# A change to a kernel

A Trainium2 kernel in raw Bass. Each change is traced through the code before it is run; then its result is given, and at the end why.

## The inputs

From the reference program:

~~~python
D_MODEL = 2048
BATCH = 1
SEQ = 256
DEPTH = 1
SSM_GROUP = 16
SSM_WIDTH = D_MODEL // 2
SSM_GROUPS = SSM_WIDTH // SSM_GROUP
SSM_STATE = 64
DT_MIN = 0.001
DT_MAX = 0.1
N_HEADS = 16
QK_NOPE = 128
QK_ROPE = 64
V_HEAD = 128
Q_LORA = 512
KV_LORA = 512
ROPE_THETA = 10000.0
BLOCK_Q = 128
N_BRANCHES = 2
GATE_WIDTH = N_BRANCHES * D_MODEL
IN_WIDTH = SSM_WIDTH + Q_LORA + KV_LORA + QK_ROPE + GATE_WIDTH
D_FF = -(-8 * D_MODEL // (3 * 256)) * 256
DEEPNORM_ALPHA = (2.0 * DEPTH) ** 0.25
DEEPNORM_BETA = (8.0 * DEPTH) ** -0.25
LN_EPS = 1e-5
RMS_EPS = 1e-6
kernel_name = "hybrid_s5_mla_gated_deepnorm"
~~~

The reference program's inputs, by name, type and shape:

~~~text
x: float32 [1, 256, 2048]
positions: int32 [1, 256]
w_in: float32 [1, 2048, 6208]
ssm_lambda_re: float32 [1, 64, 64]
ssm_lambda_im: float32 [1, 64, 64]
ssm_log_dt: float32 [1, 64]
ssm_b_re: float32 [1, 64, 64, 16]
ssm_b_im: float32 [1, 64, 64, 16]
ssm_c_re: float32 [1, 64, 16, 64]
ssm_c_im: float32 [1, 64, 16, 64]
ssm_d: float32 [1, 64, 16]
w_glu: float32 [1, 1024, 4096]
q_norm_g: float32 [1, 512]
w_uq: float32 [1, 512, 3072]
kv_norm_g: float32 [1, 512]
w_ukv: float32 [1, 512, 4096]
w_out: float32 [1, 2048, 2048]
ln1_g: float32 [1, 2048]
ln1_b: float32 [1, 2048]
w_ffn_gate: float32 [1, 2048, 5632]
w_ffn_up: float32 [1, 2048, 5632]
w_ffn_down: float32 [1, 5632, 2048]
ln2_g: float32 [1, 2048]
ln2_b: float32 [1, 2048]
~~~

## The kernel

This version passes the check below. Parts that the changes do not touch are left out, as marked.

~~~python
from contextlib import ExitStack
import numpy as np
import concourse.bass as bass
from concourse import mybir
P = 128
TOK = 256
D = 2048
SSM_W, LORA, ROPE, HEADS = 1024, 512, 64, 16
GROUP, STATE = 16, 64
D_FF = 5632
ALPHA = 2.0 ** 0.25
LN_EPS, RMS_EPS = 1e-5, 1e-6
SM_SCALE = 1.0 / (192.0 ** 0.5)
KT = D // P
FT = D_FF // P
# ... lines 16 to 18 left out
RING = 4
HG = HEADS // 4
# ... lines 21 to 23 left out
PT = PAIRS // HG
# ... lines 25 to 27 left out
HEAD_PER, HEAD_HOLE = 24, 5
GLU0 = HEAD0 + HEAD_PER * HG
GLU_PER = 4
OUT0 = GLU0 + GLU_PER * 8
OUT_PER = 8
FFN0 = OUT0 + OUT_PER * 4
FFN_PER, FFN_TURNS = 8, FT // 2
DOWN0 = FFN0 + FFN_PER * FFN_TURNS
DOWN_PER = 22
HEAD_REAL = HEAD_PER - 1
D_HEAD0 = HEAD0 - FRONT_HOLES
D_GLU0 = D_HEAD0 + HEAD_REAL * HG
D_OUT0 = D_GLU0 + 32
D_FFN0 = D_OUT0 + 32
D_DOWN0 = D_FFN0 + FFN_PER * FFN_TURNS
C_ID, C_MASK, C_T, C_ONES, C_INVF, C_HALFPI, C_RMSEPS, C_LNEPS = 0, 128, 384, 640, 768, 769, 770, 771
C_N = 772
P_CG, P_D, P_G1, P_B1 = 0, 8, 16, 32
P_N = 48
# ... lines 47 to 50 left out
NEG = -1.0e30
F32 = mybir.dt.float32
F32R = mybir.dt.float32r
I32 = mybir.dt.int32
ALU = mybir.AluOpType
ACT = mybir.ActivationFunctionType
POOL_HEAD = (10, 13, 16, 19)
DVE_HEAD = tuple(k for k in range(HEAD_PER) if k != HEAD_HOLE and k not in POOL_HEAD)
# ... lines 59 to 66 stand in the diff
DVE_HEAD_STEPS = 63
DVE_GLU_STEPS = 2
DVE_OUT_STEPS = 2
class Steps:
    def __init__(self, eng, sem):
        self.eng, self.sem, self.base, self.n = eng, sem, 0, 0
    def __call__(self, ins):
        ins.then_inc(self.sem, 1)
        self.n += 1
    def wait(self):
        self.eng.wait_ge(self.sem, self.base + self.n)
# ... lines 78 to 83 left out
def build(nc, slabs, x, pos, consts, cols, ssm, ssm_b, ssm_c, ln_rows, out):
    with ExitStack() as ctx:
        def sem(name):
            return ctx.enter_context(nc.semaphore(name))
# ... lines 88 to 95 left out
        col = at("col", o, [P, P_N]); o += 192
        stats = at("stats", o, [P, 2, 4, 6]); o += 192
        moments = at("moments", o, [P, 2, 2]); o += 32
        rstd = at("rstd", o, [P, 2]); o += 32
# ... lines 100 to 102 left out
        xT = at("xT", a0, [P, KT, 2, TOK], F32R)
        rows = at("rows", a0, [P, 2, D])
        gb = at("gb", a0 + 16384, [P, 2, D])
# ... lines 106 to 113 left out
        mixT = at("mixT", a1, [P, KT, 2, TOK], F32R)
        hT = at("hT", a1, [P, KT, 2, TOK], F32R)
        a2 = a1 + 32768
        kmat = at("kmat", a2, [P, PT, P])
        tmp = at("tmp", a2, [P, 4, TOK])
# ... lines 119 to 121 left out
        mla = at("mla", o, [P, KT, TOK])
        xrow = at("xrow", o, [P, 2, D]); o += 16384
        gate = at("gate", o, [P, KT, TOK]); o += 16384
# ... lines 125 to 146 left out
        assert o <= a3 + FT * 2 * TOK * 4 and a3 + FT * 2 * TOK * 4 + 4 * PAIRS <= nc.sbuf_usable_end
        bpar = at("bpar", a1, [P, 2, PAIRS, GROUP])
        bprod = at("bprod", a1 + 4096, [P, 4, PAIRS * GROUP])
        posi = at("posi", a2, [P, TOK], I32)
        ang = at("ang", a2 + 1024, [P, 3, TOK])
        squares = at("squares", a1 + 24576, [P, 8, TOK])
        rinv = at("rinv", a2, [P, 2, TOK])
# ... lines 154 to 160 stand in the diff
        raw_ready = [sem(f"raw_ready{s}") for s in range(RING)]
        hi_ready, lo_dve, lo_pool, slab_used = sem("hi_ready"), sem("lo_dve"), sem("lo_pool"), sem("slab_used")
        half_done, row_free = sem("half_done"), sem("row_free")
        tile_free = [sem(f"tile_free{b}") for b in range(2)]
        rope_read, glu_a_read = sem("rope_read"), sem("glu_a_read")
        in_x = [sem(f"in_x{n}") for n in range(4)]
        in_ident, in_cst, in_ssm, in_small, in_rows, in_gb = sem("in_ident"), sem("in_cst"), sem("in_ssm"), sem("in_small"), sem("in_rows"), sem("in_gb")
        out_stored = sem("out_stored")
        dve_step, act_step = sem("dve_step"), sem("act_step")
        xt_psum, xt_hi, xt_lo = sem("xt_psum"), sem("xt_hi"), sem("xt_lo")
        ssm_exp, ssm_phase, ssm_trig = sem("ssm_exp"), sem("ssm_phase"), sem("ssm_trig")
        rope_phase, rope_trig = sem("rope_phase"), sem("rope_trig")
        sq_ready, ss_psum, rms_root, c_ready, c_hi, c_lo = (sem(n) for n in (
            "sq_ready", "ss_psum", "rms_root", "c_ready", "c_hi", "c_lo"))
        phase_ready, trig_ready, bu_psum, rotated, states_ready = (
            sem(n) for n in ("phase_ready", "trig_ready", "bu_psum", "rotated", "states_ready"))
        pad_zero, u_zero, c_zero, k_zero, in_u, in_d, in_y = (sem(n) for n in (
            "pad_zero", "u_zero", "c_zero", "k_zero", "in_u", "in_d", "in_y"))
        b_base, c_base, b_powers, c_powers, wt_psum, wb_ready, k_psum, k_ready, y_psum, y_ready = (sem(n) for n in (
            "b_base", "c_base", "b_powers", "c_powers", "wt_psum", "wb_ready", "k_psum", "k_ready", "y_psum", "y_ready"))
        qk_ready, scores, max_ready, exp_done, prob_ready, pt_psum, pt_copied = (
            sem(n) for n in ("qk_ready", "scores", "max_ready", "exp_done", "prob_ready",
                             "pt_psum", "pt_copied"))
        o_psum, o_read, v_ready = sem("o_psum"), sem("o_read"), sem("v_ready")
# ... lines 185 to 192 stand in the diff
            "shift_ready", "out_normed", "out_scaled", "out_ready_pool"))
        def blocks(a):
            return a[:].rearrange("p c n (b g x) -> p c n b g x", b=STEP, g=2)
        block = ctx.enter_context(nc.Block())
        @block.sync
        def _(sy):
            def load(at_dram, s, done, count):
                sy.wait_ge(done, count)
                sy.dma_start(raw[:, s:s + 1, :], slabs[bass.ds(at_dram, 1)].rearrange("a p n -> p a n")
                             ).then_inc(raw_ready[s], 16)
            def skip(s, done, count):
                sy.wait_ge(done, count)
                sy.sem_inc(raw_ready[s], 16)
            def late(v):
                return lo_dve, v - RING - GLU0 + LO_GLU + 1
            x_v = x.rearrange("(t p) d -> p t d", p=P)
            def load_x(n):
                cut = slice(n * 512, (n + 1) * 512)
                sy.dma_start(xrow[:, :, cut], x_v[:, :, cut]).then_inc(in_x[n], 16)
            def first_slab(s):
                sy.dma_start(raw[:, s:s + 1, :], slabs[s:s + 1].rearrange("a p n -> p a n")
                             ).then_inc(raw_ready[s], 16)
            sy.dma_start(cst[:, 0:P], consts[:, 0:P]).then_inc(in_ident, 16)
# ... lines 216 to 221 left out
            sy.dma_start(sp[:, 0:3, :], ssm).then_inc(in_ssm, 16)
            sy.dma_start(cst[:, P:C_N], consts[:, P:C_N]).then_inc(in_cst, 16)
            first_slab(2)
            first_slab(3)
            load(4, 0, lo_dve, 1)
            load(5, 1, lo_dve, 2)
            sy.dma_start(bpar[:], ssm_b).then_inc(in_small, 16)
            load(6, 2, lo_dve, 3)
            sy.dma_start(cP[:], ssm_c).then_inc(in_small, 16)
            sy.dma_start(col[:], cols).then_inc(in_small, 16)
            sy.dma_start(posi[:], pos.to_broadcast([P, TOK])).then_inc(in_small, 16)
            for b in range(STEP):
                for q in range(4):
                    sy.dma_start(d4[32 * b:32 * b + 32, q, :], cols[32 * q:32 * q + 32, P_D:P_D + UT]).then_inc(in_d, 16)
            load(7, 3, lo_dve, 4)
            with sy.Fori(2, FRONT_TURNS - 1) as i:
                for k in range(FRONT_PER):
                    load(i * FRONT_PER + k, k, lo_dve, i * FRONT_PER + k - (RING - 1))
            for k in range(FRONT_PER):
                v = (FRONT_TURNS - 1) * FRONT_PER + k
                if k < FRONT_PER - FRONT_HOLES:
                    load(v, k, lo_dve, v - (RING - 1))
                else:
                    skip(k, lo_dve, v - (RING - 1))
# ... lines 246 to 249 left out
            def spread_u(n):
                if n == 0:
                    sy.wait_ge(u_zero, 2)
                    for e in range(2):
                        sy.wait_ge(tile_free[e], FREE0[e])
                for b, q in pieces(n):
                    j = (b + 1) % STEP
                    sy.dma_start(u4[32 * b:32 * b + 32, q:PAIRS:4, shift(b):shift(b) + NC],
                                 ustage[32 * q:32 * q + 32, :, j, :]).then_inc(in_u, 16)
            def gather_y(m0, m1, n):
                if n == 0:
                    sy.wait_ge(bu_psum, HG)
                    sy.wait_ge(y_ready, m1 + 1)
                for b, q in pieces(n):
                    j = (b + 1) % STEP
                    sy.dma_start(yb[32 * q:32 * q + 32, m0:m1, j, :],
                                 u4[32 * b:32 * b + 32, 4 * m0 + q:4 * m1:4, shift(b):shift(b) + NC]).then_inc(in_y, 16)
            def head_loads(i, spread=False, gather=False):
                for k in range(HEAD_PER):
                    before = k - RING - (RING if k - RING == HEAD_HOLE else 0)
                    if before < 0:
                        done, count = lo_dve, i * N_DVE + (LO_HEAD + before + 1)
                    elif before in POOL_HEAD:
                        done, count = lo_pool, i * N_POOL + (POOL_HEAD.index(before) + 1)
                    else:
                        done, count = lo_dve, i * N_DVE + (LO_HEAD + DVE_HEAD.index(before) + 1)
                    if k == HEAD_HOLE:
                        skip(k % RING, done, count)
                    else:
                        load(i * HEAD_REAL + D_HEAD0 + k - (k > HEAD_HOLE), k % RING, done, count)
                    if spread and k in U_AT:
                        spread_u(U_AT.index(k))
                    if gather and k in Y_AT:
                        gather_y(0, UT - 2, Y_AT.index(k))
            head_loads(0, spread=True)
            with sy.Fori(1, HG - 1) as i:
                head_loads(i)
            head_loads(HG - 1, gather=True)
            def rows_in(i):
                sy.wait_ge(slab_used, GLU0)
                sy.dma_start(rows[:, :, bass.ds(i * 512, 512)],
                             x_v[:, :, bass.ds(i * 512, 512)]).then_inc(in_rows, 16)
            for k in range(8):
                load(D_GLU0 + k, k % RING, *late(GLU0 + k))
# ... lines 294 to 297 left out
            with sy.Fori(2, 4) as i:
                for k in range(4):
                    load(i * 4 + D_GLU0 + k, k, *late(i * 4 + GLU0 + k))
                rows_in(i)
            with sy.Fori(0, 4) as i:
                for k in range(4):
                    load(i * 4 + (D_GLU0 + 16) + k, k, *late(i * 4 + (GLU0 + 16) + k))
                sy.dma_start(gb[:, :, bass.ds(i * 512, 512)],
                             ln_rows[0:1, :, bass.ds(i * 512, 512)].to_broadcast([P, 2, 512])).then_inc(in_gb, 16)
            with sy.Fori(0, 8) as i:
# ... lines 308 to 329 stand in the diff
            for t, (c0, c1, c2) in enumerate(OUT_CUT):
                sy.wait_ge(out_ready, 2 * t + 1)
                store(t, c0, c1)
                if t == 0:
                    sy.wait_ge(out_ready, 2)
                    store(0, c1, c2)
                sy.wait_ge(out_ready_pool, t + 1)
                store(t, c2, D)
            sy.wait_ge(out_ready, 4)
            store(1, c1, c2)
            sy.wait_ge(out_stored, 6 * 16)
        def low_part(eng, unit, v, s, done, empty_after=0):
# ... lines 342 to 352 stand in the diff
                nc.gpsimd.memset(u4[:, :, c:c + 1], 0.0).then_inc(u_zero, 1)
            nc.gpsimd.memset(ca[:], 0.0).then_inc(c_zero, 1)
            nc.gpsimd.memset(wpad[:], 0.0).then_inc(pad_zero, 1)
            for i in range(HG):
                if i:
                    po.wait_ge(y_psum, i)
# ... lines 359 to 378 stand in the diff
                po.wait_ge(out_normed, t + 1)
                nc.gpsimd.tensor_tensor(rows[:, t, c2:], rows[:, t, c2:], gb[:, 0, c2:], ALU.mult).then_inc(out_scaled, 1)
                po.wait_ge(out_scaled, t + 1)
                nc.gpsimd.tensor_tensor(rows[:, t, c2:], rows[:, t, c2:], gb[:, 1, c2:], ALU.add).then_inc(out_ready_pool, 1)
        @block.scalar
        def _(ac):
            st = Steps(ac, act_step)
            def high(i, start, per, k, hole=(), empty=0):
                if k % per in hole:
                    return
                s = (start + k) % RING
                v = i * per + (start + k)
                if isinstance(i, int) and i == 0 and start + k < RING:
                    ac.wait_ge(raw_ready[s], 16)
                else:
                    ac.wait_ge(raw_ready[s], i * (16 * per // RING) + 16 * ((start + k) // RING + 1))
                    ac.wait_ge(slab_used, v - (RING - 1))
                while (k + 1 + empty) % per in hole:
                    empty += 1
                nc.scalar.activation(whi[:, s, :], raw[:, s, :], ACT.Copy).then_inc(hi_ready, 1 + empty)
            for k in range(8):
# ... lines 400 to 402 left out
                if k == 3:
                    high(0, 0, FRONT_PER, 0)
            for k in (1, 2, 3):
                high(0, 0, FRONT_PER, k)
# ... lines 407 to 409 left out
            def front_copy(i, e, slot):
                ac.wait_ge(slab_used, i * 4 + 2 * e + 2)
                nc.scalar.activation(zT[:, bass.ds(slot, 1), :], ps[:, e:e + 1, 0:TOK], ACT.Copy).then_inc(tile_free[e], 1)
            def u_copy(m):
                e = (m + 1) % 2
                ac.wait_ge(slab_used, 2 * m + 20)
                nc.scalar.activation(ustage[:, m, :, :].rearrange("p j k -> p k j"),
                                     ps[:, e, 0:TOK].rearrange("p (k j) -> p k j", j=STEP), ACT.Copy).then_inc(tile_free[e], 1)
            high(0, FRONT0, FRONT_PER, RING)
            high(0, FRONT0, FRONT_PER, RING + 1)
# ... lines 420 to 422 left out
            high(0, FRONT0, FRONT_PER, RING + 2)
            ac.wait_ge(ssm_phase, 2)
            nc.scalar.activation(sp[:, 5, :], theta[:, 0:PAIRS], ACT.Sin, scale=TWO_PI).then_inc(ssm_trig, 1)
            st(nc.scalar.activation(sp[:, 6, :], theta[:, 0:PAIRS], ACT.Abs))
            st.wait()
            nc.scalar.activation(sp[:, 6, :], sp[:, 6, :], ACT.Sin, scale=-TWO_PI,
                                 bias=cst[:, C_HALFPI:C_HALFPI + 1]).then_inc(ssm_trig, 1)
            high(0, FRONT0, FRONT_PER, RING + 3)
            front_copy(0, 1, 1)
            with ac.Fori(1, 4) as i:
# ... lines 433 to 440 left out
            nc.scalar.activation(ropecs[:, 0, :], ropecs[:, 0, :], ACT.Sin, scale=-1.0,
                                 bias=cst[:, C_HALFPI:C_HALFPI + 1]).then_inc(rope_trig, 1)
# ... lines 443 to 454 left out
            for n in range(2):
                ac.wait_ge(ss_psum, n + 1)
                nc.scalar.activation(rinv[:, n, :], ps[:, SC + n, 0:TOK], ACT.Sqrt, scale=1.0 / LORA,
                                     bias=cst[:, C_RMSEPS:C_RMSEPS + 1]).then_inc(rms_root, 1)
# ... lines 459 to 477 left out
            def trig(n, part):
                if part == 0:
                    ac.wait_ge(phase_ready, n + 1)
                    nc.scalar.activation(sinT[:], cosT[:], ACT.Sin, scale=TWO_PI).then_inc(trig_ready, 1)
# ... lines 482 to 485 left out
                nc.scalar.activation(cosT[:], cosT[:], ACT.Sin, scale=-TWO_PI,
                                     bias=cst[:, C_HALFPI:C_HALFPI + 1]).then_inc(trig_ready, 1)
# ... lines 488 to 490 left out
            def y_high(m):
                ac.wait_ge(y_act, 1 if m < UT - 2 else 2)
                ac.wait_ge(y_psum, HG)
                nc.scalar.activation(yT[:, m, 0, :].rearrange("p (k j) -> p j k", j=STEP), yb[:, m], ACT.Copy).then_inc(y_hi, 1)
            def head_turn(i, last=False):
                def hp(k):
                    high(i, HEAD0, HEAD_PER, k, (HEAD_HOLE,))
                def latent(k, to, h):
                    if h % 2 == 0:
                        ac.wait_ge(half_done, i * 6 + (k + h // 2 + 1))
                    else:
                        ac.wait_ge(slab_used, i * HEAD_PER + (HEAD0 + k + h // 2 + 1))
# ... lines 503 to 509 left out
                def tanh_gate(g):
                    ac.wait_ge(slab_used, i * HEAD_PER + (HEAD0 + 10 + 2 * g))
# ... lines 512 to 514 left out
                    nc.scalar.activation(to, ps[:, g % 2:g % 2 + 1, 0:TOK], ACT.Tanh, scale=0.5).then_inc(tile_free[g % 2], 1)
# ... lines 516 to 518 left out
                def base():
                    ac.wait_ge(pad_zero, i + 1)
                    for g in range(2):
                        half = slice(64 * g, 64 * g + 64)
                        nc.scalar.activation(blocks(wpad)[half, :, :, STEP - 1, g, :],
                                             bbar[half, :, bass.ds(i * PT, PT), :], ACT.Copy).then_inc(b_base, 1)
                    ac.wait_ge(c_zero, 1)
                    for g in range(2):
                        half = slice(64 * g, 64 * g + 64)
                        nc.scalar.activation(blocks(ca)[half, :, :, STEP - 1, g, :].rearrange("p c n x -> p n c x"),
                                             cP[half, bass.ds(i * PT, PT), :, :], ACT.Copy).then_inc(c_base, 1)
# ... lines 530 to 545 left out
                def values_out():
                    for t in range(2):
                        if t == 0:
                            ac.wait_ge(half_done, i * 6 + 6)
                        else:
                            ac.wait_ge(slab_used, i * HEAD_PER + HEAD0 + 8)
# ... lines 552 to 589 left out
            with ac.Fori(0, HG - 1) as i:
                head_turn(i)
            head_turn(HG - 1, last=True)
# ... lines 593 to 595 left out
            def glu_high(i, k):
                high(i, GLU0, GLU_PER, k + RING)
            def gate_tanh(i, e):
                ac.wait_ge(slab_used, i * GLU_PER + (GLU0 + 2 * e + 2))
                nc.scalar.activation(tmpB[:, e, :], ps[:, 2 * e + 1, 0:TOK], ACT.Tanh, scale=0.5).then_inc(glu_tanh, 1)
            def mix_high(kt, e):
                ac.wait_ge(mix_sum, kt + 1)
                nc.scalar.activation(mixT[:, bass.ds(kt, 1), 0, :], tmpB[:, 4 + e:5 + e, :], ACT.Copy, scale=0.5).then_inc(mix_hi, 1)
            def glu_turn(i, first):
                if not first:
# ... lines 606 to 614 left out
            with ac.Fori(1, 8) as i:
                glu_turn(i, False)
            mix_high(KT - 1, 1)
            def norm_root(t, count):
                ac.wait_ge(var_ready, count)
                nc.scalar.activation(rstd[:, t:t + 1], moments[:, t, 1:2], ACT.Sqrt, bias=cst[:, C_LNEPS:C_LNEPS + 1]
                                     ).then_inc(root_ready, 1)
            def first_root():
                nc.scalar.activation(start[:, 5:6], cst[:, C_ONES:C_ONES + 1], ACT.Sqrt)
            with ac.Fori(0, 3) as i:
                for k in range(OUT_PER):
                    high(i, OUT0, OUT_PER, k + RING)
            for k in range(RING):
                high(3, OUT0, OUT_PER, k + RING)
            first_root()
            norm_root(0, 1)
# ... lines 631 to 646 stand in the diff
                    high(i, FFN0, FFN_PER, 4 * e + 3 + RING)
                    ac.wait_ge(ffn_prod, i * 2 + e + 1)
                    nc.scalar.activation(act[:, bass.ds(i * 2 + e, 1), 0, :], tmp[:, 3:4, :], ACT.Copy).then_inc(act_hi, 1)
            ffn_turn(0, True)
            with ac.Fori(1, FFN_TURNS) as i:
                ffn_turn(i, False)
            with ac.Fori(0, DOWN_PER - 1) as i:
                for k in range(4):
                    high(i, DOWN0, 4, k + RING)
            first_root()
            for t in range(2):
# ... lines 658 to 660 left out
                nc.scalar.activation(rows[:, t, c2:], rows[:, t, c2:], ACT.Identity, bias=sm[:, t:t + 1],
                                     scale=rstd[:, t:t + 1]).then_inc(out_normed, 1)
        @block.tensor
        def _(pe):
            mm = nc.tensor.matmul
            def head_low(i, k):
                if k in POOL_HEAD:
                    pe.wait_ge(lo_pool, i * N_POOL + (POOL_HEAD.index(k) + 1))
                else:
# ... lines 670 to 677 stand in the diff
                for n, kt in enumerate(kts):
                    hi = whi[:, s, (b + n) * P:(b + n + 1) * P]
                    lo = wlo[:, s, (b + n) * P:(b + n + 1) * P]
                    mm(ps[:, bank, 0:TOK], hi, src[:, kt, 0, :], start=(first and n == 0), stop=False)
                    mm(ps[:, bank, 0:TOK], hi, src[:, kt, 1, :], start=False, stop=False)
                    ins = mm(ps[:, bank, 0:TOK], lo, src[:, kt, 0, :], start=False,
                             stop=(last and n == len(kts) - 1))
                return ins
            def feature_tile(bank, s, b, src, kts, first, last):
                for n, kt in enumerate(kts):
                    hi = whi[:, s, (b + n) * P:(b + n + 1) * P]
                    lo = wlo[:, s, (b + n) * P:(b + n + 1) * P]
                    mm(ps[:, bank, :], hi, src[:, kt].rearrange("p a t -> p (a t)"),
                       start=(first and n == 0), stop=False)
                    done = last and n == len(kts) - 1
                    ins = mm(ps[:, bank, TOK:512], lo, src[:, kt, 0, :], start=False, stop=done)
                return ins
            def row_tile(bank, s, t, src, kts, first, last):
                for n, kt in enumerate(kts):
                    hi, lo = whi[:, s, n * 512:(n + 1) * 512], wlo[:, s, n * 512:(n + 1) * 512]
                    xh, xl = src[:, kt, 0, t * P:(t + 1) * P], src[:, kt, 1, t * P:(t + 1) * P]
                    mm(ps[:, bank, :], xh, hi, start=(first and n == 0), stop=False)
# ... lines 700 to 713 left out
            def front_half(i, e, h, empty_after=0):
                pe.wait_ge(lo_dve, i * 4 + (2 * e + h + 1))
                fold_tile(e, 2 * e + h, 0, xT, range(8 * h, 8 * h + 8), h == 0, h == 1
                          ).then_inc(slab_used, 1 + empty_after)
# ... lines 718 to 729 left out
            with pe.Fori(1, 6) as i:
# ... lines 731 to 742 left out
            with pe.Fori(0, HG) as i:
# ... lines 744 to 746 left out
                def latent_tiles(k, n0, n_tiles, src0, extra=0):
# ... lines 748 to 753 left out
                    ins.then_inc(slab_used, 1 + extra)
# ... lines 755 to 820 left out
                def gate_half(n):
# ... lines 822 to 828 left out
                    ins.then_inc(slab_used, 1)
# ... lines 830 to 838 left out
                for h in range(2):
# ... lines 840 to 844 left out
                    ins.then_inc(slab_used, 1)
# ... lines 846 to 858 left out
            for half in (0, 1):
                for e in range(2):
                    if half == 0:
                        pe.wait_ge(tile_free[e], HG * HEAD_TILES + FREE0[e])
                        late_low(GLU0 + e)
# ... lines 864 to 866 left out
                    if half == 1:
                        ins.then_inc(slab_used, 1)
            def glu_tile(i, e):
                late_low(i * GLU_PER + (GLU0 + e))
                fold_tile(e, e, 0, yT, range(UT), True, True).then_inc(slab_used, 1)
            pe.wait_ge(rotated, HG + 1)
            glu_tile(0, 2)
            glu_tile(0, 3)
            with pe.Fori(1, 8) as i:
# ... lines 876 to 878 left out
            def panel(src, src_ready, n_slabs, slot0, v, low, m):
                def part(k, t):
                    if t == 0:
                        pe.wait_ge(src_ready, 2 * k + 2)
                        low(v + k)
                    if k == 0:
                        row_bank(m + t)
                    ins = row_tile(t, (slot0 + k) % RING, t, src, (2 * k, 2 * k + 1), k == 0, k == n_slabs - 1)
                    if t == 0 and k == n_slabs - 1:
                        ins.then_inc(half_done, 1)
                    if t == 1:
                        ins.then_inc(slab_used, 1)
                for k in range(n_slabs - RING):
                    part(k, 0)
                    part(k, 1)
                for t in range(2):
                    for k in range(n_slabs - RING, n_slabs):
                        part(k, t)
            pe.wait_ge(glu_a_read, KT - 1)
            pe.wait_ge(glu_tanh, KT - 1)
            with pe.Fori(0, 4) as i:
                panel(mixT, mix_lo, OUT_PER, 0, i * OUT_PER + OUT0, late_low, i * 2)
            def turn_h(k, t):
                for a in range(2):
                    ins = nc.tensor.transpose(ps[:, 2 + k % 6, a * TOK + t * P:a * TOK + (t + 1) * P],
                                              rows[:, t, (2 * k + a) * P:(2 * k + a + 1) * P], ident)
                if t == 1:
# ... lines 906 to 915 stand in the diff
                h, n = k // 8, k % 8
# ... lines 917 to 940 stand in the diff
            with pe.Fori(1, FFN_TURNS) as i:
# ... lines 942 to 948 stand in the diff
            st = Steps(ve, dve_step)
            V = nc.vector
            def front_low(v):
                low_part(ve, V, v, v % RING, lo_dve, FRONT_HOLES if v == HEAD0 - FRONT_HOLES - 1 else 0)
            for k in range(8):
                ve.wait_ge(xt_hi, k + 1)
                V.tensor_tensor(xT[:, 2 * k:2 * k + 2, 1, :], ps[:, 2 + k % 6, :].rearrange("p (a t) -> p a t", a=2),
                                xT[:, 2 * k:2 * k + 2, 0, :].bitcast(F32), ALU.subtract).then_inc(xt_lo, 1)
# ... lines 957 to 962 left out
            def s5_angle():
# ... lines 964 to 967 left out
                st(V.tensor_scalar(w[1], w[0], MAGIC, None, ALU.add)); st.wait()
                st(V.tensor_scalar(w[1], w[1], MAGIC, None, ALU.subtract)); st.wait()
                V.tensor_tensor(theta[:, 0:PAIRS], w[0], w[1], ALU.subtract).then_inc(ssm_phase, 1)
                st(V.tensor_tensor(w[2], re, re, ALU.mult))
                st(V.tensor_tensor(w[3], im, im, ALU.mult)); st.wait()
                st(V.tensor_tensor(w[2], w[2], w[3], ALU.add)); st.wait()
                st(V.reciprocal(w[2], w[2]))
            def s5_coefficient():
# ... lines 976 to 979 left out
                st(V.tensor_scalar(cs, aR, -1.0, None, ALU.add))
# ... lines 981 to 983 left out
                st(V.tensor_tensor(w[0], w[0], w[1], ALU.add))
                st(V.tensor_tensor(w[4], sn, re, ALU.mult))
                st(V.tensor_tensor(w[3], cs, im, ALU.mult)); st.wait()
                st(V.tensor_tensor(w[1], w[4], w[3], ALU.subtract))
                st(V.tensor_tensor(w[0], w[0], w[2], ALU.mult)); st.wait()
                st(V.tensor_tensor(w[1], w[1], w[2], ALU.mult))
            def s5_powers():
# ... lines 991 to 998 left out
                st(V.tensor_tensor(bR, t[0], t[1], ALU.subtract))
# ... lines 1000 to 1010 left out
                st(V.tensor_scalar(t[0], theta[:], MAGIC, None, ALU.add)); st.wait()
                st(V.tensor_scalar(t[0], t[0], MAGIC, None, ALU.subtract)); st.wait()
# ... lines 1013 to 1028 left out
            def rope_angle():
                st(V.tensor_copy(ang[:, 0, :], posi[:])); st.wait()
                st(V.tensor_scalar(ang[:, 0, :], ang[:, 0, :], cst[:, C_INVF:C_INVF + 1], None, ALU.mult)); st.wait()
                st(V.tensor_scalar(ang[:, 1, :], ang[:, 0, :], INV_2PI, MAGIC, ALU.mult, ALU.add)); st.wait()
                st(V.tensor_scalar(ang[:, 1, :], ang[:, 1, :], MAGIC, None, ALU.subtract)); st.wait()
                for part in (PI_A, PI_B, PI_C):
                    st(V.scalar_tensor_tensor(ang[:, 0, :], ang[:, 1, :], -part, ang[:, 0, :], ALU.mult, ALU.add)); st.wait()
# ... lines 1036 to 1044 left out
            ve.wait_ge(slab_used, 18)
# ... lines 1046 to 1067 left out
            for n in range(2):
                for m in range(CT * n, CT * n + CT):
                    ve.wait_ge(c_hi, m + 1)
                    V.tensor_tensor(cT[:, m, 1, :], zT[:, m, :], cT[:, m, 0, :].bitcast(F32), ALU.subtract).then_inc(c_lo, 1)
# ... lines 1072 to 1083 left out
            with ve.Fori(0, HG) as i:
# ... lines 1085 to 1118 left out
                def phases():
# ... lines 1120 to 1123 left out
                    st(V.tensor_scalar(sinT[:], cosT[:], MAGIC, None, ALU.add)); st.wait()
                    st(V.tensor_scalar(sinT[:], sinT[:], MAGIC, None, ALU.subtract)); st.wait()
                    V.tensor_tensor(cosT[:], cosT[:], sinT[:], ALU.subtract).then_inc(phase_ready, 1)
# ... lines 1127 to 1149 left out
                def turn_forward():
# ... lines 1151 to 1157 left out
                    V.tensor_tensor(xR, prod[:, 0], prod[:, 2], ALU.subtract).then_inc(states_ready, 1)
                    V.tensor_tensor(xI, states[:, 0], states[:, 1], ALU.add).then_inc(states_ready, 1)
                def y_out():
# ... lines 1161 to 1167 left out
                    for r, off in parts:
                        u_ = u4[r, bass.ds(i * PT, PT), off:off + NC]
                        V.tensor_tensor(u_, u_, of_pairs(ps[r, YP, :]), ALU.add).then_inc(y_ready, 1)
                def softmax_max(h):
# ... lines 1172 to 1175 left out
                    st(V.tensor_tensor_reduce(prob[:, P:384], ps[:, SC, P:384], cst[:, C_MASK:C_MASK + 2 * P], 1.0,
                                              NEG, ALU.add, ALU.max, sm[:, 1:2])); st.wait()
# ... lines 1178 to 1183 left out
                def rotate():
                    ve.wait_ge(half_done, i * 6 + 5)
                    ve.wait_ge(slab_used, i * HEAD_PER + (HEAD0 + 5))
# ... lines 1187 to 1203 left out
                def head_out(h):
# ... lines 1205 to 1207 left out
                    V.scalar_tensor_tensor(g_, g_, 1.0, ps[:, OP, 0:TOK], ALU.add, ALU.mult).then_inc(o_read, 1)
# ... lines 1209 to 1253 left out
            for m in range(UT):
                ve.wait_ge(y_hi, m + 1)
                V.tensor_tensor(yT[:, m, 1, :].rearrange("p (k j) -> p j k", j=STEP), yb[:, m],
                                yT[:, m, 0, :].rearrange("p (k j) -> p j k", j=STEP).bitcast(F32), ALU.subtract).then_inc(y_lo, 1)
            def mix(kt, e):
# ... lines 1259 to 1262 left out
                st(V.scalar_tensor_tensor(tmpB[:, 3:4, :], gate[:, bass.ds(kt, 1), :], 1.0, tmpB[:, 2:3, :],
                                          ALU.add, ALU.mult)); st.wait()
                V.scalar_tensor_tensor(tmpB[:, 4 + e:5 + e, :], tmpB[:, 3:4, :], 0.5, mla[:, bass.ds(kt, 1), :],
                                       ALU.mult, ALU.add).then_inc(mix_sum, 1)
# ... lines 1267 to 1271 left out
            def late_low(v, s):
                low_part(ve, V, v, s, lo_dve)
            def glu_turn(i, first):
                def glu_low(k):
                    late_low(i * GLU_PER + (GLU0 + k), k % RING)
                if not first:
                    mix(i * 2 - 1, 1)
                glu_low(2)
                if not first:
# ... lines 1281 to 1289 left out
            with ve.Fori(1, 8) as i:
# ... lines 1291 to 1293 left out
            mix(KT - 1, 1)
            late_low(OUT0 + 2, 2)
            mix_low(KT - 1, 1)
            late_low(OUT0 + 3, 3)
            def residual(n, t, m, half, v_last):
                if t == 0:
                    ve.wait_ge(half_done, half + 1)
                else:
                    ve.wait_ge(slab_used, v_last + 1)
                r_ = rows[:, t, bass.ds(n * 512, 512)]
                V.scalar_tensor_tensor(r_, r_, ALPHA, ps[:, t, :], ALU.mult, ALU.add).then_inc(row_free, 1)
                ve.wait_ge(row_free, m + (t + 3))
                st(V.bn_stats(stats[:, t, bass.ds(n, 1), :].rearrange("p a b -> p (a b)"), r_))
            def statistics(t):
                st.wait()
                V.bn_aggr(moments[:, t, :], stats[:, t, :, :].rearrange("p a b -> p (a b)")).then_inc(var_ready, 1)
            def inverse_root(t, count):
                ve.wait_ge(root_ready, count)
                st(V.reciprocal(rstd[:, t:t + 1], rstd[:, t:t + 1])); st.wait()
            ve.wait_ge(in_rows, 64)
            def out_low(i, k):
                late_low(i * OUT_PER + (OUT0 + RING + k), k % RING)
            def out_residual(i, t):
                residual(i, t, i * 2, i + 6 * HG, i * OUT_PER + OUT0 + OUT_PER - 1)
            with ve.Fori(0, 3) as i:
                st.enter(i, DVE_OUT_STEPS)
                for k in range(RING):
                    out_low(i, k)
                out_residual(i, 0)
                out_low(i, 4)
                out_low(i, 5)
                out_residual(i, 1)
                out_low(i, 6)
                out_low(i, 7)
# ... lines 1328 to 1358 stand in the diff
                    V.tensor_reduce(out_, ps[:, bank, :].rearrange("p (a t) -> p t a", a=2), mybir.AxisListType.X, ALU.add
                                    ).then_inc(row_free, 1)
                for e in range(2):
# ... lines 1362 to 1373 stand in the diff
                    ve.wait_ge(row_free, i * 4 + (12 + 2 * e))
                    ve.wait_ge(ffn_silu, n + 1)
                    V.tensor_tensor(tmp[:, 3, :], tmp[:, 1, :], tmp[:, 2, :], ALU.mult).then_inc(ffn_prod, 1)
                    ve.wait_ge(act_hi, n + 1)
# ... lines 1378 to 1387 stand in the diff
                residual(n, t, n * 2 + (8 + 2 * FT), n + 6 * HG + 4, n * DOWN_PER + DOWN0 + DOWN_PER - 1)
            for n in range(4):
                for k in range(RING, DOWN_PER):
                    down_low(n, k)
                if n < 3:
                    down_residual(n, 0)
                    down_low(n + 1, 0)
                    down_low(n + 1, 1)
# ... lines 1396 to 1398 left out
            for t in range(2):
# ... lines 1400 to 1402 left out
                if t == 0:
                    ve.wait_ge(in_gb, 80)
                V.scalar_tensor_tensor(sm[:, t:t + 1], moments[:, t, 0:1], -1.0, rstd[:, t:t + 1], ALU.mult, ALU.mult
                                       ).then_inc(shift_ready, 1)
                for c0, c1 in zip(OUT_CUT[t], OUT_CUT[t][1:]):
                    r_ = rows[:, t, c0:c1]
                    st(V.scalar_tensor_tensor(r_, r_, moments[:, t, 0:1], gb[:, 0, c0:c1], ALU.subtract, ALU.mult)); st.wait()
                    V.scalar_tensor_tensor(r_, r_, rstd[:, t:t + 1], gb[:, 1, c0:c1], ALU.mult, ALU.add).then_inc(out_ready, 1)
# ... lines 1411 to 1419 left out
def pack_slabs(w_in, w_uq, w_ukv, w_glu, w_out, w_gate, w_up, w_down):
# ... lines 1421 to 1429 left out
    for g in range(HG):
# ... lines 1431 to 1492 left out
~~~

## The check

Each version is built for the chip and then run in the instruction-level simulator with its race detector on. The run must end, and the outputs must be finite and agree with the reference within bounds. A version can fail by a data race, a semaphore race, a deadlock, NaN or inf, wrong values, a read of memory that it has not written, or a refusal by the build. The simulator fills memory that was never written with NaN and refuses most reads of bytes that still belong to an earlier tile.

## Change 1, to the kernel above

~~~diff
--- before.py
+++ after.py
@@ -59,8 +59,6 @@
 N_DVE, N_POOL = len(DVE_HEAD), len(POOL_HEAD)
 LO_HEAD = HEAD0
 LO_GLU = LO_HEAD + HG * N_DVE
-LO_FFN = LO_GLU + FFN0 - GLU0
-POOL_FFN = HG * N_POOL
 HEAD_TILES = 8
 FREE0 = (9, 8)
 U_AT, Y_AT = (4, 6, 7, 8, 9), (13, 14, 15, 16, 17)
@@ -154,7 +152,6 @@
         theta = at("theta", a3 + FT * 2 * TOK * 4, [P, PAIRS])
         ps = ctx.enter_context(nc.psum_tensor("ps", [P, 8, 512], F32))
         GEMM, BU, YP, SC, TP, OP = 0, 2, 4, 5, 6, 7
-        H_POOL = (9, 11, 13)
         OUT_CUT = ((0, 512, 1024), (0, 768, 1536))
         ident = cst[:, C_ID:C_ID + P]
         tvals = cst[:, C_T:C_T + TOK]
@@ -185,8 +182,8 @@
         y_act, y_hi, y_lo = sem("y_act"), sem("y_hi"), sem("y_lo")
         glu_tanh, mix_sum, mix_hi, mix_lo = (sem(n) for n in (
             "glu_tanh", "mix_sum", "mix_hi", "mix_lo"))
-        var_ready, root_ready, normed, h_psum, h_f32, h_hi, h_lo, h_lo_pool, h_rows = (sem(n) for n in (
-            "var_ready", "root_ready", "normed", "h_psum", "h_f32", "h_hi", "h_lo", "h_lo_pool", "h_rows"))
+        var_ready, root_ready, normed, h_psum, h_dve, h_act, h_hi, h_lo, h_rows = (sem(n) for n in (
+            "var_ready", "root_ready", "normed", "h_psum", "h_dve", "h_act", "h_hi", "h_lo", "h_rows"))
         ffn_silu, ffn_prod, act_hi, act_lo, out_ready = (sem(n) for n in (
             "ffn_silu", "ffn_prod", "act_hi", "act_lo", "out_ready"))
         shift_ready, out_normed, out_scaled, out_ready_pool = (sem(n) for n in (
@@ -308,22 +305,18 @@
                 for k in range(4):
                     load(i * 4 + D_OUT0 + k, k, *late(i * 4 + OUT0 + k))
             for k in range(RING):
-                load(D_FFN0 + k, k, *late(FFN0 + k))
+                load(D_FFN0 + (0, 2, 1, 3)[k], k, *late(FFN0 + k))
             for k in range(RING):
-                load(D_FFN0 + RING + k, k, lo_pool, POOL_FFN + k + 1)
-            for k in range(RING):
-                load(D_FFN0 + 2 * RING + k, k, lo_pool, POOL_FFN + RING + k + 1)
-            for k in range(RING):
-                load(D_FFN0 + 3 * RING + k, k, lo_dve, LO_FFN + k + 1)
-            with sy.Fori(2, FFN_TURNS) as i:
+                load(D_FFN0 + RING + k, k, *late(FFN0 + RING + k))
+            with sy.Fori(1, FFN_TURNS) as i:
                 for k in range(FFN_PER):
-                    load(i * FFN_PER + D_FFN0 + k, k % RING, lo_dve, i * FFN_PER + LO_FFN + k - 3 * RING + 1)
-            sy.wait_ge(h_rows, 4)
+                    load(i * FFN_PER + (D_FFN0 + k), k % RING, *late(i * FFN_PER + (FFN0 + k)))
+            sy.wait_ge(h_rows, 16)
             sy.dma_start(gb[:], ln_rows[1:2].rearrange("a b n -> a (b n)").to_broadcast([P, 2 * D])
                          .rearrange("p (b n) -> p b n", b=2)).then_inc(in_gb, 16)
             with sy.Fori(0, DOWN_PER) as i:
                 for k in range(4):
-                    load(i * 4 + D_DOWN0 + k, k, lo_dve, i * 4 + (DOWN0 - FFN0 + LO_FFN) + k - 3 * RING + 1)
+                    load(i * 4 + D_DOWN0 + k, k, *late(i * 4 + (DOWN0 + k)))
             out_v = out.rearrange("(t p) d -> p t d", p=P)
             def store(t, c0, c1):
                 sy.dma_start(out_v[:, t, c0:c1], rows[:, t, c0:c1]).then_inc(out_stored, 16)
@@ -342,11 +335,6 @@
             eng.wait_ge(hi_ready, v + 1)
             unit.tensor_tensor(wlo[:, s, :], raw[:, s, :], whi[:, s, :].bitcast(F32), ALU.subtract
                                ).then_inc(done, 1 + empty_after)
-        def wait_h_low(eng, k):
-            if k in H_POOL:
-                eng.wait_ge(h_lo_pool, H_POOL.index(k) + 1)
-            else:
-                eng.wait_ge(h_lo, k + 1 - sum(j < k for j in H_POOL))
         @block.gpsimd
         def _(po):
             for c in (0, NC):
@@ -359,20 +347,6 @@
                     nc.gpsimd.memset(wpad[:], 0.0).then_inc(pad_zero, 1)
                 for k in POOL_HEAD:
                     low_part(po, nc.gpsimd, i * HEAD_PER + HEAD0 + k, k % RING, lo_pool)
-            for k in range(RING):
-                low_part(po, nc.gpsimd, FFN0 + k, k, lo_pool)
-            for k in H_POOL:
-                po.wait_ge(h_hi, k + 1)
-                nc.gpsimd.tensor_tensor(hT[:, k, 1, :], tmp[:, k % 4, :], hT[:, k, 0, :].bitcast(F32), ALU.subtract
-                                        ).then_inc(h_lo_pool, 1)
-            for k in range(RING, 2 * RING):
-                low_part(po, nc.gpsimd, FFN0 + k, k % RING, lo_pool)
-            po.wait_ge(in_gb, 64)
-            for t in range(2):
-                po.wait_ge(h_psum, 8)
-                nc.gpsimd.tensor_tensor(rows[:, t, :], rows[:, t, :], gb[:, 0, :], ALU.mult).then_inc(h_rows, 1)
-                po.wait_ge(h_rows, 2 * t + 1)
-                nc.gpsimd.tensor_tensor(rows[:, t, :], rows[:, t, :], gb[:, 1, :], ALU.add).then_inc(h_rows, 1)
             po.wait_ge(in_gb, 80)
             for t in range(2):
                 c2 = OUT_CUT[t][2]
@@ -631,16 +605,27 @@
             for k in range(RING, OUT_PER):
                 high(3, OUT0, OUT_PER, k + RING)
             norm_root(1, 2)
+            def scale(k):
+                ac.wait_ge(h_psum, k // 2 + 1)
+                if k >= 4:
+                    ac.wait_ge(h_lo, k - 3)
+                nc.scalar.activation(tmp[:, k % 4, :], ps[:, 2 + (k // 2) % 6, (k % 2) * TOK:(k % 2 + 1) * TOK], ACT.Identity,
+                                     bias=col[:, P_B1 + k:P_B1 + k + 1], scale=col[:, P_G1 + k:P_G1 + k + 1]
+                                     ).then_inc(h_act, 1)
             for k in range(KT):
-                ac.wait_ge(h_f32, k + 1)
+                if k % 4 < 2:
+                    scale(k + 2)
+                    ac.wait_ge(h_dve, k // 4 * 2 + k % 2 + 1)
+                else:
+                    ac.wait_ge(h_act, k // 4 * 2 + k % 2 + 1)
                 nc.scalar.activation(hT[:, k, 0, :], tmp[:, k % 4, :], ACT.Copy).then_inc(h_hi, 1)
-                if k == 10:
-                    high(0, FFN0, FFN_PER, RING)
+                if k in (11, 13):
+                    high(0, FFN0, FFN_PER, RING + (k - 11) // 2)
             def ffn_turn(i, first):
                 for e in range(2):
                     if not (first and e == 0):
                         high(i, FFN0, FFN_PER, 4 * e + RING)
-                    high(i, FFN0, FFN_PER, 4 * e + 1 + RING)
+                        high(i, FFN0, FFN_PER, 4 * e + 1 + RING)
                     ac.wait_ge(row_free, i * 4 + 11 + 2 * e)
                     nc.scalar.activation(tmp[:, 1, :], tmp[:, 0, :], ACT.Silu).then_inc(ffn_silu, 1)
                     high(i, FFN0, FFN_PER, 4 * e + 2 + RING)
@@ -670,8 +655,6 @@
                     pe.wait_ge(lo_dve, i * N_DVE + (LO_HEAD + DVE_HEAD.index(k) + 1))
             def late_low(v):
                 pe.wait_ge(lo_dve, v + (LO_GLU - GLU0 + 1))
-            def ffn_low(v):
-                pe.wait_ge(lo_dve, v + (LO_FFN - FFN0 - 2 * RING + 1))
             def row_bank(m):
                 pe.wait_ge(row_free, m + 1)
             def fold_tile(bank, s, b, src, kts, first, last):
@@ -906,10 +889,10 @@
                     ins.then_inc(h_psum, 1)
             for t in range(2):
                 for k in range(6):
-                    pe.wait_ge(normed, 2 * t + k // 4 + 1)
+                    pe.wait_ge(normed, 4 * t + k // 2 + 1)
                     turn_h(k, t)
             for k in (6, 7):
-                pe.wait_ge(h_f32, 2 * (k - 6) + 2)
+                pe.wait_ge((h_dve, h_act)[k - 6], 2)
                 for t in range(2):
                     turn_h(k, t)
             for k in range(KT):
@@ -917,24 +900,19 @@
                 if k == 0:
                     for e in range(2):
                         row_bank(8 + e)
-                wait_h_low(pe, k)
+                pe.wait_ge(h_lo, k + 1)
                 for e in range(2):
                     if n == 0:
-                        pe.wait_ge(lo_pool, POOL_FFN + 2 * e + h + 1)
-                    ins = feature_tile(e, 2 * e + h, n, hT, (k,), k == 0, k == KT - 1)
-                    if e == 0 and n == 7:
+                        late_low(FFN0 + 2 * h + e)
+                    ins = feature_tile(e, 2 * h + e, n, hT, (k,), k == 0, k == KT - 1)
+                    if n == 7:
                         ins.then_inc(slab_used, 1)
-                    if e == 1 and k == KT - 1:
-                        ins.then_inc(slab_used, 2)
             def ffn_tiles(i, e0):
                 for e in range(e0, 4):
                     row_bank(i * 4 + (8 + e))
                     for h in range(2):
                         k = 2 * e + h
-                        if e0:
-                            pe.wait_ge(lo_pool, POOL_FFN + k + 1)
-                        else:
-                            ffn_low(i * FFN_PER + (FFN0 + k))
+                        late_low(i * FFN_PER + (FFN0 + k))
                         feature_tile(e % 2, k % RING, 0, hT, range(8 * h, 8 * h + 8), h == 0, h == 1
                                      ).then_inc(slab_used, 1)
             ffn_tiles(0, 2)
@@ -942,7 +920,7 @@
                 ffn_tiles(i, 0)
             with pe.Fori(0, 2) as i:
                 for p in range(2):
-                    panel(act, act_lo, DOWN_PER, DOWN_PER * p, i * (2 * DOWN_PER) + DOWN0 + DOWN_PER * p, ffn_low,
+                    panel(act, act_lo, DOWN_PER, DOWN_PER * p, i * (2 * DOWN_PER) + DOWN0 + DOWN_PER * p, late_low,
                           i * 4 + (8 + 2 * FT + 2 * p))
         @block.vector
         def _(ve):
@@ -1328,31 +1306,37 @@
             st.leave(3, DVE_OUT_STEPS)
             for k in range(RING):
                 out_low(3, k)
+            def normalise_rows(t):
+                for c in range(4):
+                    r_ = rows[:, t, c * 512:(c + 1) * 512]
+                    V.tensor_scalar(r_, r_, moments[:, t, 0:1], rstd[:, t:t + 1], ALU.subtract, ALU.mult
+                                    ).then_inc(normed, 1)
             for t in range(2):
                 out_residual(3, t)
                 statistics(t)
                 inverse_root(t, 1 + t)
-                for h in range(2):
-                    r_ = rows[:, t, h * 1024:(h + 1) * 1024]
-                    V.tensor_scalar(r_, r_, moments[:, t, 0:1], rstd[:, t:t + 1], ALU.subtract, ALU.mult
-                                    ).then_inc(normed, 1)
+                normalise_rows(t)
+                late_low(FFN0 + t, t)
+            def scale(k):
+                ve.wait_ge(h_psum, k // 2 + 1)
+                if k >= 4:
+                    ve.wait_ge(h_lo, k - 3)
+                V.tensor_scalar(tmp[:, k % 4, :], ps[:, 2 + (k // 2) % 6, (k % 2) * TOK:(k % 2 + 1) * TOK],
+                                col[:, P_G1 + k:P_G1 + k + 1], col[:, P_B1 + k:P_B1 + k + 1], ALU.mult, ALU.add
+                                ).then_inc(h_dve, 1)
             def h_low(k):
-                if k in H_POOL:
-                    return
                 ve.wait_ge(h_hi, k + 1)
                 V.tensor_tensor(hT[:, k, 1, :], tmp[:, k % 4, :], hT[:, k, 0, :].bitcast(F32), ALU.subtract).then_inc(h_lo, 1)
+            scale(0)
+            scale(1)
             for k in range(KT):
-                if k % 2 == 0:
-                    ve.wait_ge(h_psum, k // 2 + 1)
-                if k >= 4:
-                    wait_h_low(ve, k - 4)
-                V.tensor_scalar(tmp[:, k % 4, :], ps[:, 2 + (k // 2) % 6, (k % 2) * TOK:(k % 2 + 1) * TOK],
-                                col[:, P_G1 + k:P_G1 + k + 1], col[:, P_B1 + k:P_B1 + k + 1], ALU.mult, ALU.add
-                                ).then_inc(h_f32, 1)
-                if k >= 2:
-                    h_low(k - 2)
-            h_low(KT - 2)
-            h_low(KT - 1)
+                h_low(k)
+                if k % 4 < 2 and k + 4 < KT:
+                    scale(k + 4)
+                if k in (3, 6):
+                    late_low(FFN0 + 1 + k // 3, 1 + k // 3)
+            for k in range(2):
+                late_low(FFN0 + RING + k, k)
             def ffn_turn(i, first):
                 def tile_sum(out_, bank, v):
                     ve.wait_ge(slab_used, v + 1)
@@ -1362,12 +1346,12 @@
                     n = i * 2 + e
                     v = i * FFN_PER + FFN0 + 4 * e
                     def lows(*ks):
-                        if first and e == 0:
-                            return
                         for k in ks:
+                            if first and e == 0 and k < 2:
+                                continue
                             late_low(i * FFN_PER + (FFN0 + RING + 4 * e + k), k)
                     lows(0, 1)
-                    tile_sum(tmp[:, 0, :], 0, v + 1)
+                    tile_sum(tmp[:, 0, :], 0, v + 1 + (1 if first and e == 0 else 0))
                     lows(2)
                     tile_sum(tmp[:, 2, :], 1, v + 3)
                     lows(3)
@@ -1378,10 +1362,21 @@
                     V.tensor_tensor(act[:, bass.ds(n, 1), 1, :], tmp[:, 3:4, :],
                                     act[:, bass.ds(n, 1), 0, :].bitcast(F32), ALU.subtract).then_inc(act_lo, 1)
                     ve.wait_ge(act_lo, n + 1)
+            def h_row(c):
+                cut = bass.ds(c * 256, 256)
+                r_ = rows[:, :, cut]
+                V.tensor_tensor(r_, r_, gb[:, 0:1, cut].to_broadcast([P, 2, 256]), ALU.mult).then_inc(h_rows, 1)
+                ve.wait_ge(h_rows, c * 2 + 1)
+                V.tensor_tensor(r_, r_, gb[:, 1:2, cut].to_broadcast([P, 2, 256]), ALU.add).then_inc(h_rows, 1)
             ffn_turn(0, True)
-            with ve.Fori(1, FFN_TURNS) as i:
+            ve.wait_ge(in_gb, 64)
+            ve.wait_ge(h_psum, 8)
+            with ve.Fori(1, 9) as i:
+                h_row(i - 1)
                 ffn_turn(i, False)
-            ve.wait_ge(h_rows, 4)
+            with ve.Fori(9, FFN_TURNS) as i:
+                ffn_turn(i, False)
+            ve.wait_ge(h_rows, 16)
             def down_low(n, k):
                 late_low(DOWN0 + n * DOWN_PER + k, (n * DOWN_PER + k) % RING)
             def down_residual(n, t):
~~~

### Trace

1. Hunks in order.
   - Constants: `LO_FFN`, `POOL_FFN` and `H_POOL` go.
   - Semaphores: `h_f32` and `h_lo_pool` become `h_dve` and `h_act`.
   - Sync: the first four FFN slabs load in order 0,2,1,3. All FFN and down loads wait through `late`. The gb reload waits for `h_rows` 16.
   - Pool: its FFN low parts, h low parts and row affine go.
   - ACT: gains `scale` (PSUM banks 3, 5 and 7 to `tmp`) and moves two `high` calls.
   - PE: `normed` thresholds, the bank-reuse waits, first-turn slots and `slab_used` increments change.
   - DVE: four normalise chunks per t, six early lows, `scale`, and `h_row` in turns 1..8.

2. Slab permutation. Slots 0..3 hold slabs 0,2,1,3. Does PE read them so? `feature_tile(e, 2 * h + e, ...)` uses slot 0 for (e0,h0), 1 for (e1,h0), 2 for (e0,h1), 3 for (e1,h1). The normal layout is k=2e+h, so slot 1 must hold slab 2 and slot 2 slab 1. They match. `slab_used` rises at k=7 for slots 0,1 and at k=15 for slots 2,3, giving FFN0+1..FFN0+4. Bank 0 is complete at FFN0+3, which `v + 1 + (1 if first and e == 0 else 0)` plus the inner +1 waits for. Bank 1 waits for FFN0+4.

3. Low-part sequence on DVE: FFN0+0 and +1 after the two normalises, +2 at k=3 (1+3//3), +3 at k=6 (1+6//3), then +4 and +5. `lows(0,1)` is skipped once, `lows(2)` gives +6, `lows(3)` gives +7, and e=1 gives +8..+11. The sequence is consecutive, so `lo_dve` equals LO_GLU-GLU0+v+1 after low v. `late(v)` waits for low v-4. The last turn ends with DOWN0+0..3, and down follows with k from 4. Every PE wait uses the same formula.

4. High parts. `high(3, OUT0, OUT_PER, k + RING)` for k=4..7 covers FFN0+0..3 before `norm_root(1, 2)`. Can DVE's wait in `late_low(FFN0)` between t=0 and t=1 lock? The highs need `slab_used` up to FFN0, from the last OUT panel. That panel needs lows already issued by `out_low(3,k)` and banks freed earlier; nothing there needs residual t=1. It closes. FFN0+4 at k=11 needs `slab_used` FFN0+1, thus `h_lo` 8; ACT has issued hi 0..11. FFN0+5 at k=13 needs FFN0+2, at the same PE k=7. `ffn_turn(0)` skips both for e=0 and resumes at +6, which follows Silu, whose `row_free` 11 comes from the DVE sum issued before `lows(2)`.

5. Scale handshake. DVE scales 0,1,4,5,8,9,12,13; ACT scales 2,3,6,7,10,11,14,15. ACT k=0: scale(2), `h_dve`>=1, hi 0. ACT k=4: scale(6) waits `h_lo`>=3 and `h_psum`>=4, then `h_dve`>=3, which scale(4) raised after DVE `h_low(0)`. ACT k=6: `h_act`>=3, raised by its own scale(6). ACT k=12: scale(14) waits `h_lo`>=11 and `h_psum`>=8. DVE k=8: scale(12) waits its own `h_lo` 9 and `h_psum` 7. No ring of waits appears; DVE needs at most hi k at step k, and ACT never waits for an `h_lo` beyond k-1.

6. Memory of the scale stage. Slot k%4 of `tmp` is rewritten after `h_lo` k-3, and that low part waited `h_hi`, so both readers are done. Banks: DVE reads 2, ACT 3, DVE 4, ACT 5, DVE 6, ACT 7, then DVE 2 and ACT 3 again. PE reuses bank 2 after `h_dve` 2 and bank 3 after `h_act` 2, each the count of its two readers. ACT and DVE never read one bank. The ACT form scale*in+bias with [P,1] operands from `col` equals the DVE form, and ScalarE may read PSUM.

7. `normed`. Chunk c is 512 columns; transpose pair k reads columns 256k..256k+255, chunk k//2. PE waits 4t+k//2+1, at most 7 for t=1, k=5. Who orders chunk 3 of t=1 (the eighth increment) before the transposes k=6,7 at t=1? Not a `normed` wait. The cover is `pe.wait_ge((h_dve, h_act)[k - 6], 2)`: `h_dve` 2 is raised by DVE scale(1), which stands after the chunk, `late_low(FFN0+1)` and scale(0) on the same engine. The Trainium skill's PSUM page says the VectorE queue is strict FIFO and that an engine-attached increment fires on completion. Its VectorE page says the next op does not start until the pipe empties, yet warns that this is not a visibility fence for an immediately following op and that one intervening op removes the measured staleness. The awaited increment stands on `scale(1)`, which completes after the chunk in queue order, so the written values should be the ones transposed. Whether the detector needs a direct wait is not settled by a printed line; it is the weak point.

8. First turn reuse of `tmp` and hT. `tile_sum(tmp[:, 0, :])` waits `slab_used` FFN0+3, after PE k=15 with `h_lo` 16, so all `tmp` readers have ended. hT over mixT: hi 0 follows `h_psum`, which follows the OUT panels on PE.

9. `h_row`. Turn i=1 takes columns 0..255, i=4 takes 768..1023, i=8 takes 1792..2047. `ve.wait_ge(h_rows, c * 2 + 1)` separates mult from add in place: 1, 7, 15. Total 16, which both Sync and DVE await. `in_gb` 64 is the full count of four gb loads, and `h_psum` 8 means all transposes have read `rows`. Operands are SBUF, partition start 0, shape [P,2,256] with a broadcast middle dimension. The gb reload follows `h_rows` 16 and gives 80, on which Pool waits. Sync has issued every FFN load by then, so its wait holds back no FFN slab.

10. Removed Pool work: its waits on `lo_pool` for FFN, `h_lo_pool` and `h_f32` vanish with the helpers in the printed lines. Pool goes straight to `in_gb` 80. SBUF and PSUM sizes do not grow.

11. Weighing. Counts, slots, banks and values agree on every printed path, and no cycle of waits was found. The riskiest new access is the transpose of chunk 3 at t=1, closed by the `h_dve` 2 wait only through in-order completion on VectorE. If that is not accepted, the failure would be a data race reported there. The forecast is a pass, with that reservation.

Verdict before the run: it passes the check (chance of passing: 73 in 100).

### Result

The version passed the check. It also gave the right result on a Trainium2 chip.

## Why change 1 passed

A near version failed with a data race:

~~~text
PsumBankConflict: PSUM bank conflict (core 0): Activation READ(ps) and the earlier DVE READ(ps) both use PSUM bank 2, partitions 0-31, and nothing orders them: the earlier instruction is DVE instruction #787 and engine Activation is only synchronized with DVE instructions through #782.
[cut]
~~~

From that version to this one (the hunks that bear on the fault; 3 others are left out):

~~~diff
--- before.py
+++ after.py
@@ -606,17 +606,17 @@
                 high(3, OUT0, OUT_PER, k + RING)
             norm_root(1, 2)
-            def scale_odd(k):
+            def scale(k):
                 ac.wait_ge(h_psum, k // 2 + 1)
                 if k >= 4:
                     ac.wait_ge(h_lo, k - 3)
-                nc.scalar.activation(tmp[:, k % 4, :], ps[:, 2 + (k // 2) % 6, TOK:2 * TOK], ACT.Identity,
+                nc.scalar.activation(tmp[:, k % 4, :], ps[:, 2 + (k // 2) % 6, (k % 2) * TOK:(k % 2 + 1) * TOK], ACT.Identity,
                                      bias=col[:, P_B1 + k:P_B1 + k + 1], scale=col[:, P_G1 + k:P_G1 + k + 1]
-                                     ).then_inc(h_odd, 1)
+                                     ).then_inc(h_act, 1)
             for k in range(KT):
-                if k % 2 == 0:
-                    scale_odd(k + 1)
-                    ac.wait_ge(h_even, k // 2 + 1)
+                if k % 4 < 2:
+                    scale(k + 2)
+                    ac.wait_ge(h_dve, k // 4 * 2 + k % 2 + 1)
                 else:
-                    ac.wait_ge(h_odd, k // 2 + 1)
+                    ac.wait_ge(h_act, k // 4 * 2 + k % 2 + 1)
                 nc.scalar.activation(hT[:, k, 0, :], tmp[:, k % 4, :], ACT.Copy).then_inc(h_hi, 1)
                 if k in (11, 13):
@@ -1319,22 +1318,22 @@
                 normalise_rows(t)
                 late_low(FFN0 + t, t)
-            def scale_even(k):
+            def scale(k):
                 ve.wait_ge(h_psum, k // 2 + 1)
                 if k >= 4:
                     ve.wait_ge(h_lo, k - 3)
-                V.tensor_scalar(tmp[:, k % 4, :], ps[:, 2 + (k // 2) % 6, 0:TOK], col[:, P_G1 + k:P_G1 + k + 1],
-                                col[:, P_B1 + k:P_B1 + k + 1], ALU.mult, ALU.add).then_inc(h_even, 1)
+                V.tensor_scalar(tmp[:, k % 4, :], ps[:, 2 + (k // 2) % 6, (k % 2) * TOK:(k % 2 + 1) * TOK],
+                                col[:, P_G1 + k:P_G1 + k + 1], col[:, P_B1 + k:P_B1 + k + 1], ALU.mult, ALU.add
+                                ).then_inc(h_dve, 1)
             def h_low(k):
                 ve.wait_ge(h_hi, k + 1)
                 V.tensor_tensor(hT[:, k, 1, :], tmp[:, k % 4, :], hT[:, k, 0, :].bitcast(F32), ALU.subtract).then_inc(h_lo, 1)
-            scale_even(0)
-            for k in range(2, KT):
-                if k % 2 == 0:
-                    scale_even(k)
-                h_low(k - 2)
-                if k in (5, 7):
-                    late_low(FFN0 + 2 + (k - 5) // 2, 2 + (k - 5) // 2)
-            h_low(KT - 2)
-            h_low(KT - 1)
+            scale(0)
+            scale(1)
+            for k in range(KT):
+                h_low(k)
+                if k % 4 < 2 and k + 4 < KT:
+                    scale(k + 4)
+                if k in (3, 6):
+                    late_low(FFN0 + 1 + k // 3, 1 + k // 3)
             for k in range(2):
                 late_low(FFN0 + RING + k, k)
~~~

The easiest break is the split of the PSUM reads between ACT and DVE. DVE takes k with `k % 4 < 2`, so `2 + (k // 2) % 6` gives banks 2, 4, 6, 2. ACT takes the other k, giving 3, 5, 7, 3. The two engines never read one bank in this stage, so no wait between their reads is needed.

In the near version `scale_even` read `0:TOK` and `scale_odd` read `TOK:2 * TOK` of the same bank. For k below 4 both waited on `h_psum` only, and neither `scale_even(0)` nor `scale_odd(1)` waited for the other's read. The message reports this: Activation READ and DVE READ on bank 2. The likely pair is `scale_even(0)` and `scale_odd(1)`. If `h_psum` 1 carries the order, it reaches back to the first `normed` chunk of t=1. Three more chunks, `late_low(FFN0 + 1, 1)` and `scale_even(0)` follow, which fits the step from #782 to #787.

The deciding rule is in the message and in the Trainium skill's PSUM page: two engines on one bank and quadrant collide, reads against reads and disjoint columns included. Reuse of banks 2 and 3 by PE is guarded by `pe.wait_ge((h_dve, h_act)[k - 6], 2)`, since each of the two banks then has both its readers on one engine.

The trace in hindsight. The forecast was right. Step 6 decided it: it listed the banks 2, 3, 4, 5, 6, 7, 2, 3 by engine and concluded that "ACT and DVE never read one bank". One sentence of step 10 is wrong as worded: Pool never waited on `lo_pool`, `h_lo_pool` or `h_f32`. The removed waits on them stood in Sync, PE, DVE and ACT, and `h_f32` was raised by DVE. Nothing in the forecast hung on it. The counts in steps 2 to 5 and 9 recompute as written. Step 7 left open whether chunk 3 of t=1 is ordered before transposes 6 and 7 without a `normed` wait of 8. The pass shows that the detector accepts `h_dve` 2, raised by `scale(1)` behind that chunk on DVE; the separate chip run gave the right result. Step 4 rested in part on left-out lines: the printed OUT residuals raise `row_free` by 8 and the DVE sum by 1, so the count of 11 also needs two earlier increments that are not printed.

To carry over. When PSUM evacuation is divided between ScalarE and VectorE, list the bank each engine reads for every index. Splitting one bank by columns leaves two reads that still need an order, while splitting by whole banks does not.
